# A change to a kernel

A Trainium2 kernel in raw Bass. Each change is traced through the code before it is run; then its result is given, and at the end why.

## The inputs

From the reference program:

~~~python
D_MODEL = 1024
BATCH = 1
SEQ = 512
DEPTH = 2
CHUNK = 64
N_MIXERS = 4
Q_BLOCK = 128
EPS = 1e-6
SUBLN_EPS = 1e-5
NEG = -1e30
N_BUCKETS = 32
MAX_DISTANCE = 128
N_ATT_HEADS = 8
DA_HEADS = N_ATT_HEADS
DA_DIM = D_MODEL // (2 * DA_HEADS)
DA_VDIM = 2 * DA_DIM
CONV_WIDTH = 31
SA_HEADS = N_ATT_HEADS
SA_DIM = D_MODEL // SA_HEADS
SA_LATENT = 256
IDX_HEADS = 8
IDX_DIM = 64
TOPK_MAX = 256
SA_QBLOCK = 64
SA_IN = D_MODEL + SA_LATENT + IDX_HEADS * IDX_DIM + IDX_DIM + IDX_HEADS
SG_CHUNK = 128
SG_WIDTH = 2 * D_MODEL
SG_GROUPS = 8
FFN_DIM = 2816
FFN_CONV = 3
kernel_name = "hybrid_streaming_interleaved_trunk"
~~~

The reference program's inputs, by name, type and shape:

~~~text
x: float32 [1, 512, 1024]
c: float32 [1, 1024]
rel_table: float32 [32, 8]
ada_w: float32 [2, 1024, 6144]
ada_b: float32 [2, 6144]
norm_g: float32 [2, 2, 1024]
final_g: float32 [1024]
da_w_in: float32 [1, 1024, 3072]
da_lam: float32 [1, 4, 64]
da_subln_g: float32 [1, 128]
da_w_out: float32 [1, 1024, 1024]
cv_w_pw1: float32 [1, 1024, 2048]
cv_b_pw1: float32 [1, 2048]
cv_w_dw: float32 [1, 31, 1024]
cv_b_dw: float32 [1, 1024]
cv_ln_g: float32 [1, 1024]
cv_ln_b: float32 [1, 1024]
cv_w_pw2: float32 [1, 1024, 1024]
cv_b_pw2: float32 [1, 1024]
sa_w_in: float32 [0, 1024, 1864]
sa_kv_g: float32 [0, 256]
sa_w_uk: float32 [0, 256, 8, 128]
sa_w_uv: float32 [0, 256, 8, 128]
sa_w_out: float32 [0, 1024, 1024]
sg_w_in: float32 [0, 1024, 4096]
sg_b_in: float32 [0, 4096]
sg_ln_g: float32 [0, 2048]
sg_ln_b: float32 [0, 2048]
sg_w_s: float32 [0, 8, 128, 128]
sg_b_s: float32 [0, 8, 128]
sg_w_out: float32 [0, 2048, 1024]
sg_b_out: float32 [0, 1024]
ff_w_up: float32 [2, 1024, 5632]
ff_w_dw: float32 [2, 3, 5632]
ff_b_dw: float32 [2, 5632]
ff_w_down: float32 [2, 2816, 1024]
~~~

## The kernel

This version passes the check below. Parts that the changes do not touch are left out, as marked.

~~~python
from contextlib import ExitStack
from math import exp
import numpy as np
import concourse.bass as bass
from concourse import mybir
F32 = mybir.dt.float32
F32R = mybir.dt.float32r
ALU = mybir.AluOpType
ACT = mybir.ActivationFunctionType
P = 128
D = 1024
S = 512
# ... lines 13 to 63 left out
SHIFT = (0, 24, 48, 72)
GATE = (16, 40, 64, 88)
HI_AT = (0, 2 * DK, 3 * DK, 5 * DK)
POOL_TAPS, PE_TAPS = 7, 5
MORE_PE_TAPS = {6: 2, 7: 5}
def pe_taps_of(t):
    return PE_TAPS + MORE_PE_TAPS.get(t, 0)
PRODS = POOL_TAPS
SHIFT_TILES = 3
class Count:
    def __init__(self):
        self.start, self.step, self.i, self.n = 0, 0, 0, 0
    def body(self, i):
        self.i, self.n = i, 0
    def loop(self, step):
        self.start, self.n, self.step = self.start + self.n, 0, step
    def tick(self):
        self.n += 1
        return 1
    def now(self, back=0):
        v = self.start + self.n - back
        return v + self.i * self.step if self.step else v
    def end_loop(self, bodies):
        assert self.n == self.step, (self.n, self.step)
        self.start += bodies * self.step
        self.step, self.i, self.n = 0, 0, 0
def trunk(nc, w_tiles, ada_w, params, x_in, consts, table, lam, scratch, out):
    with ExitStack() as ctx:
        cursor = [(nc.sbuf_base + 63) // 64 * 64]
        def at(name, shape, dtype, offset):
            return nc.alloc_sbuf_tensor_at(name, shape, dtype, offset=offset)
        offset_of = {}
        def sb(name, shape, dtype=F32):
            t = at(name, shape, dtype, cursor[0])
            offset_of[name] = cursor[0]
            cursor[0] += (4 * int(np.prod(shape[1:])) + 63) // 64 * 64
            return t
        def sem(name):
            return ctx.enter_context(nc.semaphore(name))
        x = sb("x", [P, DK, S])
        prm = sb("prm", [P, PARAM_COLS])
        mod = sb("mod", [P, 96])
        gain = sb("gain", [P, 4, DK])
        small = sb("small", [P, 64])
        cact = sb("cact", [P, DK])
# ... lines 109 to 114 stand in the diff
        end = cursor[0]
        w_raw = sb("w_raw", [P, 2, DK, P])
        w_hi = sb("w_hi", [P, 6, DK, P], F32R)
        w_lo = sb("w_lo", [P, 6, DK, P], F32R)
        h_base = cursor[0]
        h_hi = sb("h_hi", [P, DK, S], F32R)
        h_lo = sb("h_lo", [P, DK, S], F32R)
        pad_g = sb("pad_g", [P, S + 2])
        pad_v = sb("pad_v", [P, S + 2])
        tmp0 = sb("tmp0", [P, S])
        tmp1 = sb("tmp1", [P, S])
        rms = sb("rms", [P, S])
        tmps = (tmp0, tmp1)
        taps_g = (tmp0[:], pad_g[:, 2:S + 2])
        taps_v = (tmp1[:], pad_v[:, 2:S + 2])
        assert cursor[0] <= nc.sbuf_usable_end, (cursor[0], nc.sbuf_usable_end)
        cursor[0] = big
        qk = {}
        qk_base = cursor[0]
        for n in ("q_hi", "q_lo", "k_hi", "k_lo"):
            qk[n] = sb(n, [P, 2, S], F32R)
        q_hi, q_lo, k_hi, k_lo = (qk[n] for n in ("q_hi", "q_lo", "k_hi", "k_lo"))
        v_t = sb("v_t", [P, S])
        v_hi = sb("v_hi", [P, QT, P], F32R)
        v_lo = sb("v_lo", [P, QT, P], F32R)
        bias = sb("bias", [P, HEADS, S])
        z = sb("z", [P, 2 * P * TRI[QT]])
        pt_hi = sb("pt_hi", [P, QT, S], F32R)
        pt_lo = sb("pt_lo", [P, QT, S], F32R)
        ada_buf = sb("ada_buf", [P, 2, 2, S])
        o_base = cursor[0]
        o_t = sb("o_t", [P, HEADS, S])
# ... lines 147 to 152 stand in the diff
        o_at = o_base + 4 * (RELS_PAD + 2 * P)
        v_even = at("v_even", [P, S], F32, offset_of["v_hi"])
        v_odd = at("v_odd", [P, S], F32, offset_of["v_lo"])
        tab = at("tab", [N_BUCKETS, HEADS], F32, o_at)
        rel_rows = at("rel_rows", [HEADS, RELS_PAD], F32, o_at + 64)
        lam_t = at("lam_t", [P, 4, HD], F32, o_at + 64 + 4 * RELS_PAD)
        lam_p = at("lam_p", [P, 2, HD], F32, o_at + 64 + 4 * RELS_PAD + 16 * HD)
        first_sums = (acc[:], v_t[:], v_even[:], v_odd[:])
        piece_bytes = 4 * 2 * S
        homes_of_pieces = [offset_of["ada_buf"] + piece_bytes * n for n in range(2)]
        homes_of_pieces += [offset_of[t] + piece_bytes * (2 + n) for t in ("h_hi", "h_lo") for n in range(2)]
        homes_of_pieces += [qk_base + piece_bytes * n for n in range(4)]
        homes_of_pieces += [offset_of["z"] + piece_bytes * n for n in range(6)]
        ada_first = [at(f"ada_first{p}", [P, 2, S], F32, o) for p, o in enumerate(homes_of_pieces)]
        a_lo_at = offset_of["a_lo"]
        ada_mid = at("ada_mid", [P, 2, 2, S], F32, a_lo_at + 4 * S * 2 * MID)
        acc_mid = at("acc_mid", [P, S], F32, a_lo_at + 4 * S * (2 * MID + 4))
        ada_late = at("ada_late", [P, 4, 2, S], F32, h_base)
        acc_late = at("acc_late", [P, LATE, S], F32, h_base + 4 * 2 * S * 4)
        cursor[0] = big
        u_pad = sb("u_pad", [P, 2, TAPS - 1 + S])
        y = sb("y", [P, DK, S])
        acc_p = sb("acc_p", [P, 2, S])
        prod = sb("prod", [P, PRODS, S])
        sig = sb("sig", [P, S])
        diag = sb("diag", [P, 2, pe_taps_of(DK - 1), P])
        delta = sb("delta", [P, S])
        rstd = sb("rstd", [P, S])
        dev_sq = sb("dev_sq", [P, DK, S])
        assert cursor[0] <= end
        psum = ctx.enter_context(nc.psum_tensor("psum", [P, 8, S], F32))
        SC, PT, OB = 3, 5, 7
        FIRST_TURNS, FIRST_SQ, FIRST_SUM, FIRST_OUT, TABLE_AT = (4, 5), 4, 5, 3, 6
        BIAS_AT = (6, 3, 6, 3, 6, 3, 6, 6)
        WARM = 3
        def turn(n, m):
            return psum[:, 4 + m % 3] if n else psum[:, FIRST_TURNS[m % 2]]
        ACC_B, ACC_A, TAPS_PE, SHIFT_AT = 4, 5, 6, 7
        SUM_AT, SQ_AT = 0, 1
        DELTA_AT, RSTD_AT, SILU_AT = 4, 5, 6
        params_in, consts_in = sem("params_in"), sem("consts_in")
        x_landed = [sem(f"x_landed{n}") for n in range(4)]
        raw_landed = [sem("raw_landed0"), sem("raw_landed1")]
        ada_first_landed = [sem(f"ada_first_landed{n}") for n in range(16)]
        lam_in, first_sum = sem("lam_in"), sem("first_sum")
        ada_landed = [sem(f"ada_landed{n}") for n in range(2)]
# ... lines 199 to 205 stand in the diff
        bias_ready = sem("bias_ready")
        pool_conv = sem("pool_conv")
        hi_done = sem("hi_done")
        act_setup = sem("act_setup")
        sq_ready = sem("sq_ready")
        log_ready = sem("log_ready")
        rms_ready = sem("rms_ready")
        h_hi_ready = sem("h_hi_ready")
# ... lines 214 to 219 stand in the diff
        diag_ready = sem("diag_ready")
        delta_copied = sem("delta_copied")
        devsq_ready, ln_rstd, ln_silu = sem("devsq_ready"), sem("ln_rstd"), sem("ln_silu")
        used = sem("used")
        ada_mm = sem("ada_mm")
        q_done, k_done, sc_done, pt_done = sem("q_done"), sem("k_done"), sem("sc_done"), sem("pt_done")
        o_done, ms_done, ysum_mm, dsq_mm = sem("o_done"), sem("ms_done"), sem("ysum_mm"), sem("dsq_mm")
        dve_step = sem("dve_step")
        dve_setup = sem("dve_setup")
        ada_used = sem("ada_used")
        sq_added = sem("sq_added")
        t_ready, h_ready = sem("t_ready"), sem("h_ready")
        sc_read = sem("sc_read")
        pt_read = sem("pt_read")
        qk_lo, p_ready, o_normed = sem("qk_lo"), sem("p_ready"), sem("o_normed")
        x_done = sem("x_done")
        conv_g, taps_done, act_ready = sem("conv_g"), sem("taps_done"), sem("act_ready")
        gated = sem("gated")
        u_ready, y_ready = sem("u_ready"), sem("y_ready")
        delta_ready = sem("delta_ready")
        taps_mm = sem("taps_mm")
        shift_ready, dev_ready, var_ready, ln_t = sem("shift_ready"), sem("dev_ready"), sem("var_ready"), sem("ln_t")
        def col(name, n=0):
            if isinstance(n, int):
                return prm[:, PARAMS[name] + n:PARAMS[name] + n + 1]
            return prm[:, bass.ds(n + PARAMS[name], 1)]
        def mcol(n):
            return mod[:, n:n + 1] if isinstance(n, int) else mod[:, bass.ds(n, 1)]
        def tile_of(t, n):
            return t[:, n, :] if isinstance(n, int) else t[:, bass.ds(n, 1), :].rearrange("p o s -> p (o s)")
        def f(t):
            return t.bitcast(F32)
        def lin(i, base, step):
            return base + step * i if isinstance(i, int) else i * step + base
        def piece(t, n):
            return t[n] if isinstance(n, int) else t[bass.ds(n, 1)].rearrange("o p n -> p (o n)")
        EPS5, NEG_LAM, SUB_G, EPS6, LSUM, LEXP, TABLE = 0, 1, 2, 3, 4, 6, 50
        GATE_COL = 40
        NM, SM, RS = 8, 16, 24
        def sm(n, k=1):
            return small[:, n:n + k]
        def slot_of(ph, i, l):
            pg = ph.per_group
            if ph is OUT and isinstance(i, int) and i == 1 and l < 2:
                return 2 + 3 * l
# ... lines 265 to 379 left out
        def _(pool):
            nc.gpsimd.memset(ones[:], 1.0).then_inc(ones_ready, 1)
            def lo_tile(ph, i, l):
# ... lines 383 to 385 left out
                nc.gpsimd.tensor_tensor(w_lo[:, slot, 0:k], w_raw[:, (ph.tile + l) % 2, 0:k],
                                        f(w_hi[:, slot, 0:k]), ALU.subtract).then_inc(lo_done, 1)
# ... lines 388 to 440 left out
            for m in range(DK // 2, DK):
                nc.gpsimd.tensor_tensor(y[:, m], y[:, m], delta[:], ALU.subtract).then_inc(pool_mean, 1)
# ... lines 443 to 449 left out
        def _(act):
# ... lines 451 to 453 left out
            def split_tile(ph, i, l):
# ... lines 455 to 458 left out
                nc.scalar.activation(w_hi[:, slot, 0:k], w_raw[:, t % 2, 0:k], ACT.Copy).then_inc(hi_done, 1)
# ... lines 460 to 465 left out
            def load_table(function):
                nc.scalar.activation(sm(TABLE), ones[:, 0:1], function)
            def inverse_rms(n):
                act.wait_ge(sq_added, DK * (n + 1))
                nc.scalar.activation(rms[:], psum[:, OB], ACT.Ln, bias=sm(EPS6), scale=1.0 / D).then_inc(log_ready, 1)
                act.wait_ge(log_ready, n + 1 if n < 3 else n + 2)
                nc.scalar.activation(psum[:, OB], rms[:], ACT.Exp, scale=-0.5).then_inc(rms_ready, 1)
            for m in range(DK):
                act.wait_ge(x_landed[m // 2], 16)
                if m >= 3:
                    act.wait_ge(sq_added, m - 1)
                nc.scalar.activation(tmps[m % 2][:] if m else psum[:, FIRST_SQ], x[:, m], ACT.Square)\
                  .then_inc(sq_ready, 1)
            act.wait_ge(first_sum, 1)
            act.wait_ge(dve_step, 2)
            nc.scalar.activation(rms[:], psum[:, OB], ACT.Ln, bias=sm(EPS6), scale=1.0 / D).then_inc(log_ready, 1)
            act.wait_ge(log_ready, 1)
            nc.scalar.activation(psum[:, OB], rms[:], ACT.Exp, scale=-0.5).then_inc(rms_ready, 1)
            for l in range(2):
                split_tile(HEAD, 0, l)
            def hi_of_h(n, m):
                act.wait_ge(t_ready, 8 * n + m + 1)
                nc.scalar.activation(h_hi[:, m], turn(n, m), ACT.Identity,
                                     bias=mod[:, SHIFT[n] + m:SHIFT[n] + m + 1]).then_inc(h_hi_ready, 1)
            def rel_rows_out():
                act.wait_ge(pt_done, 1)
                nc.scalar.activation(rel_rows[:, 0:S], psum[0:HEADS, TABLE_AT, :], ACT.Copy).then_inc(pt_read, 1)
                act.wait_ge(pt_done, 2)
                nc.scalar.activation(rel_rows[:, S:RELS_PAD], psum[0:HEADS, 2, 0:RELS_PAD - S], ACT.Copy)\
                  .then_inc(pt_read, 1)
                act.wait_ge(pt_read, 2)
                act.dma_start(scratch, rel_rows[:]).then_inc(rel_out, 16)
            def bias_turned(h):
                act.wait_ge(pt_done, 3 + h)
                nc.scalar.activation(bias[:, h], psum[:, BIAS_AT[h]], ACT.Copy).then_inc(pt_read, 1)
            hi_of_h(0, 0)
            split_tile(HEAD, 0, 2)
            hi_of_h(0, 1)
            rel_rows_out()
            for m in range(2, DK // 2):
                hi_of_h(0, m)
            act.wait_ge(dve_setup, 1)
            nc.scalar.activation(sm(LEXP, 2), sm(LSUM, 2), ACT.Exp).then_inc(ms_read, 1)
            bias_turned(0)
            for m in range(DK // 2, DK):
                hi_of_h(0, m)
                bias_turned(m - DK // 2 + 1)
# ... lines 513 to 518 stand in the diff
                    return
                for m in range(DK):
                    hi_of_h(n, m)
                    if m == 2:
                        slots_free(then, 0, 1)
                    if m in (2, 4):
                        split_tile(then, 0, then.per_group + (m - 2) // 2)
            def qk_hi_of(it, c, par):
                act.wait_ge(q_done, lin(it, c + 1, 2))
                nc.scalar.activation(q_hi[:, par], psum[:, 0], ACT.Copy, scale=HD ** -0.5).then_inc(qk_hi, 1)
                act.wait_ge(k_done, lin(it, c + 1, 2))
                nc.scalar.activation(k_hi[:, par], psum[:, 1], ACT.Copy).then_inc(qk_hi, 1)
            qk_hi_of(0, 0, 0)
            for h in range(5, HEADS):
                bias_turned(h)
            split_tile(HEAD, 0, 5)
            def copy_v(it, c):
                act.wait_ge(used, lin(it, c + 1, 2))
                nc.scalar.activation(v_t[:], psum[:, 2], ACT.Copy).then_inc(v_copied, 1)
            def o_high(m):
                act.wait_ge(o_normed, m + 2)
                nc.scalar.activation(h_hi[:, m], o_t[:, m], ACT.Copy).then_inc(h_hi_ready, 1)
            def attend_act(it, c, splits, next_qk, highs=False):
                def exp_of(i, mp):
                    act.wait_ge(sc_read, lin(it, SC0 + 8 * c + 2 * i + mp + 1, 16))
                    if mp and i:
                        act.wait_ge(p_ready, lin(it, 4 * c + i, 8))
                    to = psum[:, OB, 0:P * (i + 1)] if mp else z_of(i, mp)
                    nc.scalar.activation(to, z_of(i, mp), ACT.Exp, bias=sm(NM + 2 * i + mp), scale=-1.0,
                                         accum_out=sm(SM + 2 * i + mp)).then_inc(exps, 1)
                def pt_hi_of(i):
                    act.wait_ge(pt_done, lin(it, PT0 + 5 * c + 2 + i, 10))
                    nc.scalar.activation(pt_hi[:, 0:i + 1, P * i:P * (i + 1)],
                                         psum[:, PT + (i + 1) % 2, 0:P * (i + 1)].rearrange("p (j q) -> p j q", q=P),
                                         ACT.Copy).then_inc(pt_hi_done, 1)
                def high(m):
                    if highs and m + EARLY < HEADS - 1:
                        o_high(m + EARLY)
                splits = list(splits)
                exp_of(0, 0)
                exp_of(0, 1)
                high(0)
                act.wait_ge(pt_done, lin(it, PT0 + 5 * c + 1, 10))
                nc.scalar.activation(v_hi[:].rearrange("p j d -> p (j d)"), psum[:, PT],
                                     ACT.Copy).then_inc(v_hi_done, 1)
                high(1)
                if splits:
                    split_tile(*splits.pop(0))
                exp_of(1, 0)
                exp_of(1, 1)
                high(2)
                pt_hi_of(0)
                high(3)
                if splits:
                    split_tile(*splits.pop(0))
                exp_of(2, 0)
                exp_of(2, 1)
                high(4)
                pt_hi_of(1)
                high(5)
                exp_of(3, 0)
                exp_of(3, 1)
                high(6)
                if splits:
                    split_tile(*splits.pop(0))
                pt_hi_of(2)
                if next_qk:
                    qk_hi_of(*next_qk)
                pt_hi_of(3)
                if highs:
                    for l in range(2):
                        split_tile(OUT, 1, l)
# ... lines 591 to 597 stand in the diff
                    o_high(m)
                load_table(ACT.Ln)
                act.wait_ge(ms_done, lin(it, c + 1, 2))
                nc.scalar.activation(o_sq[:], psum[:, OB], ACT.Ln, bias=sm(EPS5),
                                     scale=1.0 / (2 * HD)).then_inc(ms_read, 1)
                act.wait_ge(ms_read, lin(it, c + 2, 2))
                nc.scalar.activation(o_sq[:], o_sq[:], ACT.Exp, scale=-0.5).then_inc(o_inv, 1)
            copy_v(0, 0)
            with act.Fori(0, 3) as it:
                attend_act(it, 0, [(HEAD_FROM_2, it, j) for j in range(3)], (it, 1, 1))
                attend_act(it, 1, [(HEAD_FROM_2, it, 3 + j) for j in range(3)], (it + 1, 0, 0))
            attend_act(3, 0, [(OUT, 0, 0), (OUT, 0, 1)], (3, 1, 1))
            attend_act(3, 1, [(OUT, 0, 2), (OUT, 0, 3)], None, highs=True)
            o_high(HEADS - 1)
            def squares(i, c, base, per_group):
                for j in range(per_group):
                    n = per_group * c + j
                    act.wait_ge(x_done, lin(i, base + n + 1, 2 * per_group))
                    act.wait_ge(sq_added, lin(i, base + DK + n - 1, 2 * per_group))
                    nc.scalar.activation(tmps[n % 2][:], tile_of(x, lin(i, n, 2 * per_group)),
                                         ACT.Square).then_inc(sq_ready, 1)
            def residual_phase(ph, then, base, per_group):
                if ph.bodies == 2:
                    for c in range(2):
                        squares(0, c, base, per_group)
                        if ph is not OUT or c:
                            split_group(ph, 1, c)
                else:
                    with act.Fori(0, ph.bodies - 1) as i:
                        for c in range(2):
                            squares(i, c, base, per_group)
                            split_group(ph, i + 1, c)
                for c in range(2):
                    if c:
                        load_table(ACT.Ln)
                    squares(ph.bodies - 1, c, base, per_group)
                    if then and c == 0:
                        split_group(then, 0, 0)
            def up_phase(ph, then, layer):
                def group(i, c, nxt):
                    w = [col("ff", lin(i, 8 * (FM * layer + c) + n, 16)) for n in range(8)]
                    m = lin(i, c, 2)
                    act.wait_ge(used, lin(i, ph.group + c + 1, 2))
                    if not (isinstance(i, int) and i == 0):
                        act.wait_ge(act_ready, lin(i, FM * layer + c - 1, 2))
# ... lines 643 to 652 left out
                    nc.scalar.activation(tile_of(a_hi, m), psum[:, 2 * c], ACT.Copy).then_inc(a_hi_done, 1)
# ... lines 654 to 669 left out
            def conv_group(i, c, nxt, beside=()):
# ... lines 671 to 678 left out
                for n in range(pe_taps_of(2 * i + c) if isinstance(i, int) else PE_TAPS):
                    nc.scalar.activation(diag[:, c, n], ident[:], ACT.Copy,
# ... lines 681 to 683 left out
                for n in range(POOL_TAPS):
# ... lines 685 to 691 left out
                    else:
                        nc.scalar.activation(prod[:, b % PRODS], u_pad[:, c, n:n + S], ACT.Copy,
# ... lines 694 to 702 left out
            def dev_square(n):
# ... lines 704 to 708 left out
                nc.scalar.activation(dev_sq[:, n], y[:, m], ACT.Square).then_inc(devsq_ready, 1)
# ... lines 710 to 717 left out
            nc.scalar.activation(psum[:, DELTA_AT], delta[:], ACT.Copy).then_inc(delta_copied, 1)
# ... lines 719 to 723 left out
            for m in range(DK):
# ... lines 725 to 730 left out
                nc.scalar.activation(h_hi[:, m], at_, ACT.Copy).then_inc(h_hi_ready, 1)
# ... lines 732 to 737 left out
        def _(pe):
# ... lines 739 to 744 left out
            def ada_product(bank, *totals, at_=0):
                for j in range(at_, at_ + 4):
                    for n, total in enumerate(totals):
                        last = nc.tensor.matmul(psum[:, bank, j:j + 1], total[:, P * (j - at_):P * (j - at_ + 1)], ones[:, 0:1],
                                                start=(n == 0), stop=(n == len(totals) - 1))
                last.then_inc(ada_mm, 1)
            def square_sum(n, last):
                first = DK * (n + 1) - last
                pe.wait_ge(sq_added, first)
                nc.tensor.matmul(psum[:, OB], ones[:], rms[:], start=True, stop=False)
                for m in range(DK - last, DK):
                    pe.wait_ge(sq_ready, DK * n + m + 1)
                    nc.tensor.matmul(psum[:, OB], ones[:], tmps[m % 2][:], start=False,
                                     stop=(m == DK - 1)).then_inc(sq_added, 1)
            def keep_warm(n):
                with pe.Fori(0, n):
                    nc.tensor.matmul(psum[:, WARM, 0:P], ones[:], ones[:], start=True, stop=True)
# ... lines 762 to 776 left out
            def first_product(ch):
                pe.wait_ge(ada_used, 8 * (ch + 1))
                for j in range(4):
                    last = nc.tensor.matmul(first_to(ch + ch // 3, j), first_sums[ch][:, P * j:P * (j + 1)],
                                            ones[:, 0:1], start=ch >= 2, stop=True)
# ... lines 782 to 789 left out
            def stay_warm(n, bank=TABLE_AT):
                with pe.Fori(0, n):
                    nc.tensor.matmul(psum[:, bank, 0:P], ones[:], ones[:], start=True, stop=True)
            pe.wait_ge(ones_ready, 1)
# ... lines 794 to 797 left out
            nc.tensor.matmul(psum[:, OB], ones[:], rms[:], start=True, stop=True).then_inc(first_sum, 1)
# ... lines 799 to 821 left out
            weights_ready(HEAD, 0, 0, 2)
            first_qk(0)
            first_qk(1)
            weights_ready(HEAD, 0, 0, 3)
            pe.wait_ge(pt_read, 2)
            first_v(0)
            first_v(1)
            for k in range(2, 4):
                first_qk(k)
                first_v(k)
            last_parts()
            first_product(2)
            turn_bias(0)
            first_product(3)
            for h in (1, 2):
                turn_bias(h)
            for k in range(4, DK):
                first_qk(k)
                if k < DK - 1:
                    turn_bias(k - 1)
            for k in range(4, DK):
                first_v(k)
                if k in (4, 6):
                    turn_bias(4 + k // 2)
            pe.wait_ge(consts_in, 48)
            def head_products(it, c, steps, base=0):
                h = lin(it, c + base, 2)
                ph, cc = HEAD, (c + base) % 2
                i2 = it if base + c < 2 else it + 1
                weights_ready(ph, i2, cc, 2)
                pe.wait_ge(qk_lo, lin(it, 2 * (c + base), 4))
                for k in range(DK):
                    q_last = mm3(psum[:, 0], 3 * cc, k, h_hi[:, k], h_lo[:, k], k == 0, k == DK - 1)
                    if k == DK - 1:
                        q_last.then_inc(q_done, 1)
                    k_last = mm3(psum[:, 1], 3 * cc + 1, k, h_hi[:, k], h_lo[:, k], k == 0, k == DK - 1)
                    if k == DK - 1:
                        k_last.then_inc(k_done, 1)
                    for step in steps.get(k, ()):
                        step()
                weights_ready(ph, i2, cc, 3)
                pe.wait_ge(v_copied, h)
                for k in range(DK):
                    v_last = mm3(psum[:, 2], 3 * cc + 2, k, h_hi[:, k], h_lo[:, k], k == 0, k == DK - 1)
                    if k == DK - 1:
# ... lines 867 to 872 stand in the diff
                    if i == 0:
                        pe.wait_ge(qk_lo, lin(it, 2 * c + 2, 4))
                    for mp in range(2):
                        pe.wait_ge(sc_read, lin(it, SC0 + 8 * c + 2 * i + mp - 1, 16))
                        rows = slice(HD * mp, HD * (mp + 1))
                        q = [t[rows, c, P * i:P * (i + 1)] for t in (q_hi, q_lo)]
                        k = [t[rows, c, 0:w] for t in (k_hi, k_lo)]
                        dst = psum[:, SC + mp, 0:w]
                        nc.tensor.matmul(dst, q[0], k[0], start=True, stop=False)
                        nc.tensor.matmul(dst, q[0], k[1], start=False, stop=False)
                        nc.tensor.matmul(dst, q[1], k[0], start=False, stop=True).then_inc(sc_done, 1)
                def entry_free(e):
                    pe.wait_ge(pt_read, lin(it, PT0 + 6 * c + e - 1, 12))
                def turn_v():
                    pe.wait_ge(v_copied, lin(it, c + 1, 2))
                    entry_free(0)
                    for j in range(QT):
                        last = nc.tensor.transpose(psum[:, PT, P * j:P * (j + 1)], v_t[:, P * j:P * (j + 1)], ident[:])
                    last.then_inc(pt_done, 1)
                def turn_p(i):
                    pe.wait_ge(p_ready, lin(it, 4 * c + i + 1, 8))
                    entry_free(1 + i)
                    for j in range(i + 1):
                        last = nc.tensor.transpose(psum[:, PT + (i + 1) % 2, P * j:P * (j + 1)],
                                                   z_of(i, 0)[:, P * j:P * (j + 1)], ident[:])
                    last.then_inc(pt_done, 1)
                def output():
                    pe.wait_ge(pt_read, lin(it, PT0 + 6 * c + 5, 12))
                    pe.wait_ge(ms_read, lin(it, c + 1, 2))
                    for j in range(QT):
                        dst = psum[:, OB, P * j:S]
                        nc.tensor.matmul(dst, v_hi[:, j], pt_hi[:, j, P * j:S], start=(j == 0), stop=False)
                        nc.tensor.matmul(dst, v_hi[:, j], pt_lo[:, j, P * j:S], start=False, stop=False)
                        last = nc.tensor.matmul(dst, v_lo[:, j], pt_hi[:, j, P * j:S], start=False, stop=(j == QT - 1))
                    last.then_inc(o_done, 1)
                def ada():
                    pe.wait_ge(ada_used, lin(it, 8 * (CH0 + c + 1), 16))
# ... lines 910 to 917 stand in the diff
            with pe.Fori(0, 3) as it:
                head_products(it, 0, attention_steps(it, 0), base=1)
                head_products(it, 1, attention_steps(it, 1), base=1)
            head_products(3, 0, attention_steps(3, 0), base=1)
            def out_chunk(c, k):
                if k == 0:
                    weights_ready(OUT, 0, c, 2)
                pe.wait_ge(h_ready, DK + k + 1)
                for j in range(2):
                    last = mm3(psum[:, 2 * c + j], 3 * c + j, k, h_hi[:, k], h_lo[:, k], k == 0, k == DK - 1)
                if k == DK - 1:
                    last.then_inc(used, 1)
            pe.wait_ge(qk_lo, 2 * HEADS)
            chunks = {0: ((0, 0),), 1: ((0, 1),), 2: ((0, 2),), 3: ((0, 3),), 5: ((0, 4),), 7: ((0, 5), (0, 6)),
                      10: ((1, 0), (1, 1)), 12: ((1, 2),), 14: (), 15: tuple((1, k) for k in range(3, 7))}
            for gap, steps in sorted(attention_steps(3, 1).items()):
                for step in steps if gap != 14 else ():
                    step()
                for c, k in chunks[gap]:
                    if (c, k) == (1, 0):
                        pe.wait_ge(sc_read, SC0 + 8 * HEADS)
                    out_chunk(c, k)
            for c in range(2):
                out_chunk(c, DK - 1)
            attention_steps(3, 1)[14][0]()
            def pair(ph, i, c, ready=None, beside=()):
                weights_ready(ph, i, c, 2)
                for k in range(DK):
                    if ready is not None:
                        pe.wait_ge(h_ready, ready + k + 1)
                    for j in range(2):
                        last = mm3(psum[:, 2 * c + j], slot_of(ph, i, 2 * c + j), k, h_hi[:, k], h_lo[:, k],
                                   k == 0, k == DK - 1)
                    if k == DK // 2 - 1:
                        for step in beside:
                            step()
                last.then_inc(used, 1)
            def pairs(ph, ready, bank_sem, bank_at, bank_step):
                for c in range(2):
                    if ready is not None:
                        pair(ph, 0, c, ready)
                if ph.bodies == 2:
                    for c in range(2):
                        pe.wait_ge(bank_sem, bank_at + bank_step * (c + 1))
                        pair(ph, 1, c)
# ... lines 963 to 1023 left out
            def shift_sum(m):
                pe.wait_ge(y_ready, m + 3)
                last = nc.tensor.matmul(psum[:, SHIFT_AT], ones[:], y[:, m], start=(m == 0),
# ... lines 1027 to 1029 left out
            def dev_sums(n):
# ... lines 1031 to 1035 left out
                if m >= SHIFT_TILES:
                    last = nc.tensor.matmul(psum[:, SUM_AT], ones[:], y[:, m], start=(n == 0), stop=(n == DK - 1))
# ... lines 1038 to 1041 left out
                nc.tensor.matmul(psum[:, SQ_AT], ones[:], dev_sq[:, n], start=(n == 0),
# ... lines 1043 to 1070 left out
        def _(dve):
# ... lines 1072 to 1082 left out
            def add_squares(n, buf):
                dve.wait_ge(sq_ready, n)
                V.tensor_tensor(rms[:], rms[:], tmps[buf][:], ALU.add).then_inc(sq_added, 1)
# ... lines 1086 to 1094 left out
            def first_squares():
                for m in range(1, DK):
# ... lines 1097 to 1099 left out
                    V.tensor_tensor(rms[:] if m == DK - 1 else psum[:, FIRST_SQ], psum[:, FIRST_SQ], tmps[m % 2][:],
# ... lines 1101 to 1142 left out
            def norm_tiles(n, lo, hi):
                for m in range(lo, hi + 1):
                    if m < hi:
                        if m >= (3 if n else 2):
                            dve.wait_ge(h_ready, HI_AT[n] + m - (2 if n else 1))
                        V.scalar_tensor_tensor(out=turn(n, m), in0=x[:, m], scalar=gain[:, n, m:m + 1],
                                               in1=psum[:, OB],
                                               op0=ALU.mult, op1=ALU.mult).then_inc(t_ready, 1)
                    if m > lo:
# ... lines 1152 to 1154 left out
                        V.scalar_tensor_tensor(out=h_lo[:, m - 1], in0=turn(n, m - 1),
                                               scalar=mod[:, SHIFT[n] + m - 1:SHIFT[n] + m],
                                               in1=f(h_hi[:, m - 1]), op0=ALU.add, op1=ALU.subtract)\
# ... lines 1158 to 1174 left out
            V.tensor_tensor(sm(NEG_LAM), sm(LEXP + 1), sm(LEXP), ALU.subtract).then_inc(dve_step, own.tick())
            dve.wait_ge(dve_step, own.now())
            V.tensor_scalar(sm(NEG_LAM), sm(NEG_LAM), -LAMBDA_INIT, None, ALU.add).then_inc(dve_step, own.tick())
            def norm(n):
# ... lines 1179 to 1184 left out
                for m in range(DK):
                    V.scalar_tensor_tensor(out=x[:, m], in0=x[:, m], scalar=col("final_g", m),
                                           in1=psum[:, OB], op0=ALU.mult, op1=ALU.mult).then_inc(t_ready, 1)
            def qk_lo_of(it, c, par):
                dve.wait_ge(qk_hi, lin(it, 2 * c + 1, 4))
                V.scalar_tensor_tensor(out=q_lo[:, par], in0=psum[:, 0], scalar=HD ** -0.5, in1=f(q_hi[:, par]),
                                       op0=ALU.mult, op1=ALU.subtract).then_inc(qk_lo, 1)
                dve.wait_ge(qk_hi, lin(it, 2 * c + 2, 4))
                V.tensor_tensor(k_lo[:, par], psum[:, 1], f(k_hi[:, par]), ALU.subtract).then_inc(qk_lo, 1)
# ... lines 1194 to 1204 left out
            def o_low(m):
                dve.wait_ge(h_hi_ready, DK + m + 1)
                V.tensor_tensor(h_lo[:, m], o_t[:, m], f(h_hi[:, m]), ALU.subtract).then_inc(h_ready, 1)
            def attend(it, c, next_qk, lows=False):
                def mix(i):
# ... lines 1210 to 1212 left out
                    e1 = psum[:, OB, 0:P * (i + 1)]
# ... lines 1214 to 1218 left out
                def pt_lo_of(i):
                    dve.wait_ge(pt_hi_done, lin(it, 4 * c + i + 1, 8))
                    cols = slice(P * i, P * (i + 1))
                    V.tensor_tensor(pt_lo[:, 0:i + 1, cols],
                                    psum[:, PT + (i + 1) % 2, 0:P * (i + 1)].rearrange("p (j q) -> p j q", q=P),
                                    f(pt_hi[:, 0:i + 1, cols]), ALU.subtract).then_inc(pt_read, 1)
                def ada(n):
                    dve.wait_ge(ada_landed[n % 2], lin(it, 16 * (2 * c + n // 2 + 1), 64))
                    for kk in range(2):
                        ada_part(ada_buf[:, n % 2, kk], 2 * n + kk, acc[:],
                                 lin(it, 8 * (CH0 + c) + 2 * n + kk, 16))
                def low(m):
                    if lows and m + EARLY < HEADS - 1:
                        o_low(m + EARLY)
                low(0)
                logits(it, c, 1)
                low(1)
                dve.wait_ge(v_hi_done, lin(it, c + 1, 2))
                V.tensor_tensor(v_lo[:].rearrange("p j d -> p (j d)"), psum[:, PT],
                                f(v_hi[:].rearrange("p j d -> p (j d)")), ALU.subtract).then_inc(pt_read, 1)
                mix(0)
                logits(it, c, 2)
                low(2)
                mix(1)
                pt_lo_of(0)
                ada(0)
                logits(it, c, 3)
                low(3)
                mix(2)
                pt_lo_of(1)
                low(4)
                low(5)
                ada(1)
                mix(3)
                pt_lo_of(2)
                low(6)
                if next_qk:
                    qk_lo_of(*next_qk)
                pt_lo_of(3)
                ada(2)
                def rest_of_ada():
                    ada(3)
                    dve.wait_ge(ada_mm, lin(it, CH0 + c + 1, 2))
                    ch4 = lin(it, 4 * (CH0 + c), 8)
                    to = mod[:, ch4:ch4 + 4] if isinstance(it, int) else mod[:, bass.ds(ch4, 4)]
                    b4 = lin(it, PARAMS["ada_b"] + 4 * (CH0 + c), 8)
                    ab = prm[:, b4:b4 + 4] if isinstance(it, int) else prm[:, bass.ds(b4, 4)]
# ... lines 1266 to 1271 stand in the diff
                    o_low(m)
                dve.wait_ge(o_copied, lin(it, c + 1, 2))
                dve.wait_ge(o_inv, lin(it, c + 1, 2))
                o_g = tile_of(o_t, lin(it, c, 2))
                V.scalar_tensor_tensor(out=o_g, in0=o_g, scalar=sm(SUB_G), in1=o_sq[:],
                                       op0=ALU.mult, op1=ALU.mult).then_inc(o_normed, 1)
                if lows:
                    o_low(HEADS - 1)
                    rest_of_ada()
            logits(0, 0, 0)
            own.loop(24)
            with dve.Fori(0, 3) as it:
                own.body(it)
                attend(it, 0, (it, 1, 1))
                attend(it, 1, (it + 1, 0, 0))
            own.end_loop(3)
            attend(3, 0, (3, 1, 1))
            attend(3, 1, None, lows=True)
            def clear_sum(n):
                dve.wait_ge(t_ready, DK * n)
                V.memset(rms[:], 0.0).then_inc(dve_step, own.tick())
                dve.wait_ge(dve_step, own.now())
            def add_group(i, c, base, per_group):
                for j in range(per_group):
                    n = per_group * c + j
                    dve.wait_ge(sq_added, lin(i, base + DK + n, 2 * per_group))
                    add_squares(lin(i, base + DK + n + 1, 2 * per_group), n % 2)
            def residual(i, c, ph, base, per_group, gate, last=False):
                dve.wait_ge(used, lin(i, ph.group + c + 1, 2))
                for j in range(per_group):
                    n = per_group * c + j
                    xt = tile_of(x, lin(i, n, 2 * per_group))
                    V.scalar_tensor_tensor(out=xt, in0=psum[:, 2 * c + j], scalar=mcol(lin(i, gate + n, 2 * per_group)),
                                           in1=xt, op0=ALU.mult, op1=ALU.add).then_inc(x_done, 1)
                if not last:
                    add_group(i, c, base, per_group)
            def ada_piece(buf, total, n, first_at):
                for kk in range(2):
                    ada_part(buf[:, kk], 2 * n + kk, total[:], first_at + (2 * n + kk))
            def mid_pieces(i, c):
                for n in (2 * c, 2 * c + 1):
                    dve.wait_ge(ada_mid_landed[n % 2], lin(i, 16 * (c + 1), 32))
                    ada_piece(ada_mid[:, n % 2], acc_mid, n, lin(i, 8 * MID_CH, 8))
            def mid_out(n):
# ... lines 1316 to 1327 left out
            def up(layer):
                def group(i, c):
# ... lines 1330 to 1348 left out
                    V.tensor_tensor(tile_of(a_lo, m), psum[:, 2 * c], f(tile_of(a_hi, m)), ALU.subtract)\
# ... lines 1350 to 1418 left out
            def conv(t):
# ... lines 1420 to 1434 left out
                if shifted:
                    V.scalar_tensor_tensor(out=psum[:, ACC_B], in0=u_pad[:, c, TAPS - 2:TAPS - 2 + S],
                                           scalar=w[TAPS - 2], in1=psum[:, SHIFT_AT], op0=ALU.mult,
                                           op1=ALU.subtract).then_inc(dve_step, own.tick())
# ... lines 1439 to 1441 left out
                if shifted:
                    m = t - DK // 2
                    dve.wait_ge(y_ready, m + 3)
                    V.tensor_tensor(y[:, m], y[:, m], psum[:, SHIFT_AT], ALU.subtract).then_inc(dev_ready, 1)
# ... lines 1446 to 1467 left out
            V.scalar_tensor_tensor(out=rstd[:], in0=psum[:, SQ_AT], scalar=1.0 / D, in1=rstd[:],
                                   op0=ALU.mult, op1=ALU.subtract).then_inc(var_ready, 1)
            dve.wait_ge(delta_copied, 1)
            for m in range(DK // 2):
                V.tensor_tensor(y[:, m], y[:, m], psum[:, DELTA_AT], ALU.subtract).then_inc(dve_step, own.tick())
            dve.wait_ge(ln_rstd, 1)
            dve.wait_ge(dve_step, own.now())
            for m in range(DK + 1):
# ... lines 1476 to 1480 left out
                if m:
                    dve.wait_ge(h_hi_ready, 4 * DK + m)
                    V.tensor_tensor(h_lo[:, m - 1], psum[:, SILU_AT + (m - 1) % 2], f(h_hi[:, m - 1]), ALU.subtract)\
# ... lines 1484 to 1511 left out
def kernel(**inputs):
# ... lines 1513 to 1521 left out
    def down_tiles(w):
        t = np.zeros((DK, 3, P, D), np.float32)
        whole = tiles(w, list(range(DK)))
        at = 0
        for j, k in enumerate(DOWN_K):
            t[:, j, :, 0:k * P] = whole[:, :, at:at + k * P]
            at += k * P
# ... lines 1529 to 1557 left out
~~~

## The check

Each version is built for the chip and then run in the instruction-level simulator with its race detector on. The run must end, and the outputs must be finite and agree with the reference within bounds. A version can fail by a data race, a semaphore race, a deadlock, NaN or inf, wrong values, a read of memory that it has not written, or a refusal by the build. The simulator fills memory that was never written with NaN and refuses most reads of bytes that still belong to an earlier tile.

## Change 1, to the kernel above

~~~diff
--- before.py
+++ after.py
@@ -109,6 +109,7 @@
         gated_bias = sb("gated_bias", [P, DK])
         ident = sb("ident", [P, P])
         ones = sb("ones", [P, P])
+        ones_r = sb("ones_r", [P, P], F32R)
         big = cursor[0]
         a_hi = sb("a_hi", [P, FM, S], F32R)
         a_lo = sb("a_lo", [P, FM, S], F32R)
@@ -147,6 +148,8 @@
         assert cursor[0] <= end
         acc = at("acc", [P, S], F32, offset_of["pad_g"])
         o_sq = at("o_sq", [P, S], F32, offset_of["pad_v"])
+        sq_hi = at("sq_hi", [P, S], F32R, offset_of["pad_v"])
+        sq_lo = at("sq_lo", [P, S], F32R, offset_of["rms"])
         tables = at("tables", [P, RELS_PAD + 2 * P], F32, o_base)
         onehot, flip, mask = (tables[0:N_BUCKETS, 0:RELS_PAD], tables[:, RELS_PAD:RELS_PAD + P],
                               tables[:, RELS_PAD + P:RELS_PAD + 2 * P])
@@ -199,7 +202,7 @@
         ada_mid_landed = [sem(f"ada_mid_landed{n}") for n in range(2)]
         ada_late_landed = [sem(f"ada_late_landed{n}") for n in range(4)]
         rel_out, rel_back, store = sem("rel_out"), sem("rel_back"), sem("store")
-        ones_ready = sem("ones_ready")
+        ones_ready, ones_rounded = sem("ones_ready"), sem("ones_rounded")
         pool_mean = sem("pool_mean")
         mask_done = sem("mask_done")
         lo_done = sem("lo_done")
@@ -214,6 +217,7 @@
         qk_hi, v_copied, v_hi_done = sem("qk_hi"), sem("v_copied"), sem("v_hi_done")
         exps = sem("exps")
         pt_hi_done = sem("pt_hi_done")
+        sq_hi_done, sq_lo_done = sem("sq_hi_done"), sem("sq_lo_done")
         o_copied, o_squared, ms_read, o_inv = sem("o_copied"), sem("o_squared"), sem("ms_read"), sem("o_inv")
         pad_ready, silu_done, a_hi_done = sem("pad_ready"), sem("silu_done"), sem("a_hi_done")
         sig_ready, prod_ready = sem("sig_ready"), sem("prod_ready")
@@ -513,6 +517,8 @@
                 if m == DK // 2 + 1:
                     split_tile(HEAD, 0, 3)
             split_tile(HEAD, 0, 4)
+            act.wait_ge(ones_ready, 1)
+            nc.scalar.activation(ones_r[:], ones[:], ACT.Copy).then_inc(ones_rounded, 1)
             def norm_act(n, then=None):
                 inverse_rms(n)
                 if n == 4:
@@ -591,7 +597,9 @@
                 act.wait_ge(o_done, lin(it, c + 1, 2))
                 nc.scalar.activation(tile_of(o_t, lin(it, c, 2)), psum[:, OB], ACT.Copy).then_inc(o_copied, 1)
                 act.wait_ge(o_normed, lin(it, c + 1, 2))
-                nc.scalar.activation(o_sq[:], psum[:, OB], ACT.Square).then_inc(o_squared, 1)
+                nc.scalar.activation(psum[:, OB], psum[:, OB], ACT.Square).then_inc(o_squared, 1)
+                act.wait_ge(o_squared, lin(it, c + 1, 2))
+                nc.scalar.activation(sq_hi[:], psum[:, OB], ACT.Copy).then_inc(sq_hi_done, 1)
                 if next_qk:
                     copy_v(it, c + 1)
                 for m in range(EARLY if isinstance(it, int) and c == 0 else 0):
@@ -867,6 +875,7 @@
                         v_last.then_inc(used, 1)
                     for step in steps.get(DK + k, ()):
                         step()
+            pe.wait_ge(ones_rounded, 1)
             def attention_steps(it, c):
                 def scores(i):
                     w = P * (i + 1)
@@ -910,8 +919,9 @@
                     entry_free(5)
                     ada_product(PT + 1, acc[:])
                 def mean_square():
-                    pe.wait_ge(o_squared, lin(it, c + 1, 2))
-                    nc.tensor.matmul(psum[:, OB], ones[:], o_sq[:], start=True, stop=True).then_inc(ms_done, 1)
+                    pe.wait_ge(sq_lo_done, lin(it, c + 1, 2))
+                    nc.tensor.matmul(psum[:, OB], ones_r[:], sq_hi[:], start=True, stop=False)
+                    nc.tensor.matmul(psum[:, OB], ones_r[:], sq_lo[:], start=False, stop=True).then_inc(ms_done, 1)
                 return {0: (lambda: scores(0),), 1: (turn_v, lambda: scores(1)), 2: (lambda: scores(2),),
                         3: (lambda: scores(3), lambda: turn_p(0)), 5: (lambda: turn_p(1),), 7: (lambda: turn_p(2),),
                         10: (lambda: turn_p(3),), 12: (output,), 14: (ada,), 15: (mean_square,)}
@@ -1266,6 +1276,8 @@
                     V.tensor_tensor(to, psum[:, PT + 1, 0:4], ab, ALU.add).then_inc(pt_read, 1)
                 if not lows:
                     rest_of_ada()
+                dve.wait_ge(sq_hi_done, lin(it, c + 1, 2))
+                V.tensor_tensor(sq_lo[:], psum[:, OB], f(sq_hi[:]), ALU.subtract).then_inc(sq_lo_done, 1)
                 if next_qk:
                     logits(it, c + 1, 0)
                 for m in range(EARLY if isinstance(it, int) and c == 0 else 0):
~~~

### Trace

1. The hunks in order.
- `ones_r`, [128,128] F32R, 512 bytes per partition, placed before `big`.
- `sq_hi` at the offset of `pad_v` (where `o_sq` lies), `sq_lo` at the offset of `rms`; both [128,512] F32R, 2048 bytes.
- Semaphores `ones_rounded`, `sq_hi_done`, `sq_lo_done`.
- ACT fills `ones_r` once after `split_tile(HEAD, 0, 4)`.
- ACT squares `psum[:, OB]` (bank 7) in place, waits `o_squared`, copies it to `sq_hi`.
- PE waits `ones_rounded` once before attention.
- `mean_square` waits `sq_lo_done` and issues two F32R matmuls into bank 7.
- DVE writes `sq_lo` = bank 7 minus `sq_hi` after `rest_of_ada()`.

2. Space. Does 512 bytes more fit? In bytes, with FM = 2816/128 = 22: `a_hi` and `a_lo` 90112, `w_raw` 8192, `w_hi` and `w_lo` 49152, `h_hi` and `h_lo` 32768, pads 2 x 2112, tmps 4096, `rms` 2048, giving 190592. Adding `x` 16384, `mod` 384, `gain` 128, `small` 256, `cact` 64, `gated_bias` 64, `ident` 512 and `ones` 512 gives 208896. The Trainium skill gives about 208 KiB usable per partition, 212992. That leaves about 4096 for `prm`, the base and `ones_r`. PARAM_COLS is in left-out lines. Visible users (`ada_b` 96, `ff` 352, 31 taps by 8 tiles) suggest some 800 columns, 3200 bytes, so the sum would be near 212608 before any base. The total cannot be fully formed. It is close, and nothing printed shows it exceeding the limit.

3. The regions behind `big`. `ones_r` is 512 bytes, a multiple of 64, so `big` and `end` move together and `assert cursor[0] <= end` is unaffected. The homes of pieces come from `offset_of` and `qk_base`, so they follow.

4. `ones_r`, written before read? ACT waits `ones_ready` 1, then copies `ones` (filled by the Pool memset). PE waits `ones_rounded` 1 before any attention step. Could that wait stall for ever? ACT reaches the copy after `split_tile(HEAD, 0, 4)` and the bias turns 0 to 4. PE issues the products behind those turns ahead of its wait. After the copy ACT waits `q_done` in `qk_hi_of(0, 0, 0)`, given by `first_qk(7)`, which also comes before PE's wait. There is no cycle.

5. First chunk, it=0, c=0, on ACT. `o_done >= 1`; Copy reads bank 7 into `o_t`, `o_copied` 1. `o_normed >= 1` is met by an increment in left-out lines, since the old code waited for the same value. Square then reads and writes bank 7. Is the overwrite safe against the Copy just before it? That wait covers the previous chunk only. Both are ACT instructions of the same shape on the same bytes, and ScalarE's queue is strict FIFO per the Trainium skill. Copy needs the older value and is issued first, but no wait or explicit drain between the two covers it; the overwrite is likely accepted.

6. Square's result is then read by ACT's own Copy to `sq_hi`. This needs a completion wait, and it has one: `act.wait_ge(o_squared, lin(it, c + 1, 2))`, value 1. `o_squared` gets one increment per chunk: for it=1, c=1 the wait is 4 and four Squares have run; for it=3, c=1 it is 8.

7. Then DVE waits `sq_hi_done >= 1`, reads bank 7 and `f(sq_hi[:])`, writes `sq_lo`, increments `sq_lo_done`. It has one PSUM input and one SBUF input, and an SBUF output: legal. Is anyone else on bank 7 meanwhile? ACT goes on to `copy_v` (bank 2), `o_high` and the table load, then waits `ms_done`. PE's write to bank 7 waits `sq_lo_done`. So the bank is used by one engine at a time.

8. PE: first matmul start=True, second start=False stop=True. The first clears and overwrites, the second adds. MATMULs complete in program order, so `ms_done` on the second covers both. `sq_hi`, `sq_lo` and `ones_r` were all written as F32R. The sum of hi and lo carries the squares more finely than a single rounded operand; 1.0 survives rounding. Values should hold.

9. Reuse of `pad_v`. ACT's Ln writes `o_sq` over `sq_hi` after `ms_done`; that implies PE finished reading and, through `sq_lo_done`, that DVE did too. The next chunk's `sq_hi` write waits `o_normed` g+1, whose last increment is the DVE instruction that reads `o_sq`. Ordered at g=1, at g=4 and at g=7.

10. Reuse of `rms`. Does something live there during attention? The printed earlier users are the first norm: PE's `first_sum` matmul, then ACT's Ln into `rms` and Exp from it. ACT issues that Exp long before the first `sq_hi` Copy, and its `rms_ready` feeds DVE's norm tiles before attention. Across chunks, DVE writes `sq_lo` for g+1 after `sq_hi_done` g+2, which follows `o_normed`, `o_inv` and `ms_done` of chunk g. After attention, `clear_sum` memsets `rms`; it is defined below `attend(3, 1, None, lows=True)`, so DVE issues it after waiting `o_inv` 8, which follows the last `ms_done`. Its calls are in left-out lines, but cannot precede the definition.

11. Does the DVE wait create a cycle with `ada`? For a loop chunk, DVE runs `ada(3)`, waits `ada_mm` (PE step 14), then waits `sq_hi_done`. PE runs step 12 `output`, 14 `ada`, 15 `mean_square`. Step 14 needs only `ada_used` and `entry_free(5)`, both fed by DVE before the new wait. Step 12 needs `pt_read` from `pt_lo_of(3)`, also before. ACT's `sq_hi` needs `o_done` from step 12. ACT's `copy_v` needs `used`, signalled at k=7 of V before step 15 runs. The chain ends.

12. Last chunk (3,1), `lows=True`: `rest_of_ada` runs late, and PE skips gap 14 until the end. DVE reaches `sq_lo` after `ada(2)`, which needs landed DMAs only. PE reaches gap 15 after `out_chunk(1, 2)`, which needs `o_low(2)`, issued by DVE before the new wait. `mean_square` gets `sq_lo_done` 8, then chunks 3 to 6 run on lows already issued. `rest_of_ada` comes after `o_low(7)`, and PE's final `ada` answers it. No hang.

13. `own` counts. The DVE instruction increments `sq_lo_done`, not `dve_step`, so `own.loop(24)` still balances: 24 ticks are asserted and none was added or removed.

14. Weighing. The riskiest new access is `sq_lo` over `rms`, closed by `dve.wait_ge(sq_hi_done, lin(it, c + 1, 2))` before the write and by `o_inv` before `clear_sum`. The in-place Square of bank 7 is next; the `o_squared` wait closes the read after it, but no wait or explicit drain closes its overwrite against the Copy just before it. What also remains open is the thin margin of SBUF space in step 2, which would show as a build refusal; the printed lines do not establish it. The forecast is that the version passes.

Verdict before the run: it passes the check (chance of passing: 82 in 100).

### Result

The version passed the check.

## Why change 1 passed

A near version read memory that it had not written, or went out of bounds:

~~~text
RuntimeError: Attempt to read data for sbuf tensor ones_r_58 (id: 15) accessed memory that's potentially conflicting with
  - ones_57 (line 94, 
~~~

From that version to this one:

~~~diff
--- before.py
+++ after.py
@@ -110,5 +110,5 @@
         ident = sb("ident", [P, P])
         ones = sb("ones", [P, P])
-        ones_r = at("ones_r", [P, P], F32R, offset_of["ones"])
+        ones_r = sb("ones_r", [P, P], F32R)
         big = cursor[0]
         a_hi = sb("a_hi", [P, FM, S], F32R)
@@ -203,5 +203,5 @@
         ada_late_landed = [sem(f"ada_late_landed{n}") for n in range(4)]
         rel_out, rel_back, store = sem("rel_out"), sem("rel_back"), sem("store")
-        ones_ready = sem("ones_ready")
+        ones_ready, ones_rounded = sem("ones_ready"), sem("ones_rounded")
         pool_mean = sem("pool_mean")
         mask_done = sem("mask_done")
@@ -518,4 +518,6 @@
                     split_tile(HEAD, 0, 3)
             split_tile(HEAD, 0, 4)
+            act.wait_ge(ones_ready, 1)
+            nc.scalar.activation(ones_r[:], ones[:], ACT.Copy).then_inc(ones_rounded, 1)
             def norm_act(n, then=None):
                 inverse_rms(n)
@@ -874,4 +876,5 @@
                     for step in steps.get(DK + k, ()):
                         step()
+            pe.wait_ge(ones_rounded, 1)
             def attention_steps(it, c):
                 def scores(i):
~~~

The place most likely to break is the stationary operand of the new F32R matmuls. `ones` is an F32 tensor filled by the Pool memset, and `nc.tensor.matmul(psum[:, OB], ones_r[:], sq_hi[:], start=True, stop=False)` reads `ones_r`. Here `ones_r = sb("ones_r", [P, P], F32R)` has bytes of its own, `nc.scalar.activation(ones_r[:], ones[:], ACT.Copy).then_inc(ones_rounded, 1)` writes them under that name, and `pe.wait_ge(ones_rounded, 1)` stands before every `mean_square`.

The near version laid `ones_r` over `ones` by `at("ones_r", [P, P], F32R, offset_of["ones"])` and had neither the Copy nor the wait. Its message says that reading `ones_r_58` accessed memory conflicting with `ones_57`: the bytes belonged to another tensor, and nothing had written them as `ones_r`. The rule comes from the check's statement and the message: for most reads, the bytes have to be read under the tensor that wrote them, and this matmul's read of `ones_r` is one of those.

`sq_hi` and `sq_lo` also overlay other tensors, but each is fully written before its read, by the `sq_hi_done` and `sq_lo_done` producers.

The alias would have held 1.0 in the same four bytes; its effect on a chip is not run.

The trace in hindsight. Steps 4 and 8 decided it: `ones_r` is written under its own name before PE reads it.

Step 7 says "the bank is used by one engine at a time" after its own list of the users of bank 7; the printed waits on `o_done`, `sq_hi_done`, `sq_lo_done` and `ms_done` support it. Step 2's bytes recount: 190592 from `a_hi` to `rms`, 208896 with the named small tensors, 4096 left. Its "some 800 columns" for `prm` was a guess from left-out lines; the pass settles that the build had room. Steps 4, 5 and 10 also rest partly on left-out lines (`first_qk`, the `o_normed` increments, the `clear_sum` calls).

No step's conclusion is false. Step 9 counts the chunks from 1 and step 10 from 0, and step 10's list of earlier users of `rms` leaves out the printed DVE write in `first_squares`, whose result PE's `first_sum` matmul reads.

To carry over. When a matmul is moved to F32R by giving a constant a second tensor name, check that its bytes are written under the new name, and that the reader waits for that write.
